# A change to a kernel

A Trainium2 kernel in Tile for eight cores. Each change is traced through the code before it is run; then its result is given, and at the end why.

## The inputs

From the reference program:

~~~python
D_MODEL = 2048
BATCH = 1
SEQ = 256
DEPTH = 2
CHUNK = 64
EPS = 1e-6
N_EVEN = (DEPTH + 1) // 2
N_ODD = DEPTH // 2
GMLP_BLOCK = 128
A_HEADS = 8
A_HEAD_DIM = D_MODEL // 2 // A_HEADS
D_A = A_HEADS * A_HEAD_DIM
POOL_WINDOWS = (2, 4, 8, 16)
B_GROUPS = len(POOL_WINDOWS)
B_GROUP_DIM = D_MODEL // 2 // B_GROUPS
D_B = B_GROUPS * B_GROUP_DIM
C_HEADS = 16
Q_LORA = 512
KV_LORA = 512
NOPE_DIM = 128
ROPE_DIM = 64
V_DIM = 128
ROPE_THETA = 10000.0
Q_BLOCK = 128
D_FF = -(-8 * D_MODEL // (3 * 256)) * 256
kernel_name = "hybrid_gmlp_pool_mla_stream_trunk"
_drawn_inputs = setup_float32
def setup_float32(seed: int = 0) -> dict:
    key = jax.random.key(0)
    ks = jax.random.split(key, 24)
    f32 = jnp.float32
    def w(k, shape, fan_in):
        return jax.random.normal(k, shape, f32) * (fan_in ** -0.5)
    def gain(k, shape):
        return 1.0 + 0.05 * jax.random.normal(k, shape, f32)
    return {
        'x': jax.random.normal(ks[0], (BATCH, SEQ, D_MODEL), f32),
        'g_mix': gain(ks[1], (DEPTH, D_MODEL)),
        'g_ffn': gain(ks[2], (DEPTH, D_MODEL)),
        'g_final': gain(ks[3], (D_MODEL,)),
        'w_in_ab': w(ks[4], (N_EVEN, D_MODEL, 2 * D_A + D_B), D_MODEL),
        'g_v': gain(ks[5], (N_EVEN, D_A)),
        'w_s': w(ks[6], (N_EVEN, A_HEADS, GMLP_BLOCK, GMLP_BLOCK), GMLP_BLOCK),
        'b_s': 1.0 + 0.1 * jax.random.normal(ks[7], (N_EVEN, A_HEADS, GMLP_BLOCK), f32),
        'w_pool': w(ks[8], (N_EVEN, B_GROUPS, B_GROUP_DIM, B_GROUP_DIM), B_GROUP_DIM),
        'pool_scale': 1.0 + 0.1 * jax.random.normal(ks[9], (N_EVEN, D_B), f32),
        'w_out_ab': w(ks[10], (N_EVEN, D_A + D_B, D_MODEL), D_A + D_B),
        'w_in_c': w(ks[11], (N_ODD, D_MODEL, Q_LORA + KV_LORA + ROPE_DIM), D_MODEL),
        'g_cq': gain(ks[12], (N_ODD, Q_LORA)),
        'g_ckv': gain(ks[13], (N_ODD, KV_LORA)),
        'w_uq': w(ks[14], (N_ODD, Q_LORA, C_HEADS * (NOPE_DIM + ROPE_DIM)), Q_LORA),
        'w_ukv': w(ks[15], (N_ODD, KV_LORA, C_HEADS * (NOPE_DIM + V_DIM)), KV_LORA),
        'w_out_c': w(ks[16], (N_ODD, C_HEADS * V_DIM, D_MODEL), C_HEADS * V_DIM),
        'w_gate': w(ks[17], (DEPTH, D_MODEL, D_FF), D_MODEL),
        'w_up': w(ks[18], (DEPTH, D_MODEL, D_FF), D_MODEL),
        'w_down': w(ks[19], (DEPTH, D_FF, D_MODEL), D_FF),
    }
def setup_float32(seed=0):
    import zlib
    import numpy as np
    out = dict(_drawn_inputs(seed))
    spreads = {}
    factors = {'g_v': 3.106, 'g_cq': 8.0, 'g_ckv': 6.845}
    for name, (base, spread) in spreads.items():
        noise = np.random.default_rng([zlib.crc32(name.encode()), seed]).standard_normal(out[name].shape)
        drawn = base * np.exp(spread * noise) if base else spread * noise
        out[name] = __import__('jax').numpy.asarray(drawn.astype(out[name].dtype))
    for name, factor in factors.items():
        out[name] = (out[name] * factor).astype(out[name].dtype)
    return out
def setup_inputs():
    return {k: jnp.asarray(v).astype(jnp.bfloat16) for k, v in setup_float32(0).items()}
~~~

## The kernel

This version passes the check below. Lines that stand in the diff are not repeated here, as marked.

~~~python
import numpy as np
from contextlib import ExitStack
from concourse import mybir
import concourse.bass as bass
BF = mybir.dt.bfloat16
HF = mybir.dt.float16
F32 = mybir.dt.float32
# ... lines 8 to 21 stand in the diff
        "w_s": (None, A8, None, None),
        "b_s": (None, A8, None),
        "w_pool": (None, ("core_a", "core_b"), None, "hbm"),
        "pool_scale": (None, A8),
        "w_out_ab": (None, None, A8),
        "w_uq": (None, None, A8),
        "w_ukv": (None, None, A8),
        "w_out_c": (None, None, A8),
        "w_gate": (None, None, A8),
        "w_up": (None, None, A8),
        "w_down": (None, None, A8),
# ... lines 33 to 39 stand in the diff
            cnt = min(tt + 1, win)
            b[max(0, tt - win + 1):tt + 1, tt] = 1.0 / cnt
            b[tt, tt] -= 1.0
        out[g, :, 0:256] = b[0:128, :]
        out[g, :, 256:384] = b[128:256, 128:256]
    return out
def rope_table():
    pos = np.arange(256, dtype=np.float32)
    inv = (10000.0 ** (-np.arange(0, 64, 2, dtype=np.float32) / 64)).astype(np.float32)
    ang = inv[:, None] * pos[None, :]
    c, s = np.cos(ang), np.sin(ang)
    cos = np.concatenate([c, c, c, c], 0)
    sin = np.concatenate([-s, s, -s, s], 0)
    return np.stack([cos, sin], 1).astype(np.float32)
def kernel(tc, ins, outs):
    nc = tc.nc
    out = outs[0]
    ET = mybir.EngineType
    es = ExitStack()
    with es:
        W = es.enter_context(tc.sbuf_pool(name="w", bufs=1))
        C = es.enter_context(tc.sbuf_pool(name="c", bufs=1))
        T = es.enter_context(tc.sbuf_pool(name="t", bufs=2))
        P = es.enter_context(tc.psum_pool(name="p", bufs=1))
        es.enter_context(tc.manual_schedule(engines={ET.PE, ET.SP, ET.Pool, ET.DVE, ET.Activation}))
        band_d = nc.inline_tensor(band_table().reshape(4 * 128, 384), name="bandtab")
        rope_d = nc.inline_tensor(rope_table().reshape(128, 512), name="ropetab")
# ... lines 67 to 155 stand in the diff
        indm = C.tile([128, 128], BF, name="indm")
        nc.vector.memset(indm[:], 0.0)
        nc.vector.memset(indm[0:1, 0:64], 1.0)
        stats = []
        for i in range(2):
            st = C.tile([128, 256], F32, name=f"stat{i}")
            nc.gpsimd.memset(st[:], 0.0)
            stats.append(st)
        stats = [stats[i % 2] for i in range(5)]
        qr = [C.tile([128, 256], HF, name=f"qr{h}") for h in range(2)]
# ... lines 166 to 172 stand in the diff
        xb = [C.tile([128, 8, 256], HF, name=f"xb{j}", tag=f"xb{j}") for j in range(2)]
        xc = xa
        at = C.tile([128, 4, 256], HF, name="at_tail")
        ap_ = [C.tile([128, 8, 256], HF, name=f"act{i}") for i in range(5)]
        ya = ap_[0:2]
        cbuf = ap_[2]
        vst = C.tile([128, 8, 2], F32, name="vst")
        fst = [C.tile([128, 8, 1], F32, name=f"fst{b}") for b in range(2)]
        cur = {}
        def open_cc(n, shared):
            cm = tc.collective(replica_groups=GROUPS, shared_outs=shared, sems=n)
            cur["cm"] = cm
            cur["cc"] = cm.__enter__()
            cur["i"] = 0
        def close_cc():
            cur["cm"].__exit__(None, None, None)
        def ag(dst, src, pat="R p f -> S p R f", **kw):
            cc = cur["cc"]
            s = cc.sems[cur["i"]]
            cur["i"] += 1
            n = cc.remote_dma_broadcast_einops(dst, src, remote_sem=s, repeat=pat, **kw)
            cc.wait_inc(s, n, acquire=[dst])
        STAT = "R p f -> S (R p) f"
        def mm(o, l, r, st, sp):
            nc.tensor.matmul(o, l, r, start=st, stop=sp, skip_group_check=True)
        epst = C.tile([128, 1], F32, name="epst")
        nc.vector.memset(epst[:], EPS)
        def rsqrt(o, ms, scale=1.0):
            nc.scalar.activation(o, ms, ACTF.Sqrt, bias=epst[:, 0:1], scale=scale)
            nc.vector.reciprocal(o, o)
        def sumsq_row(sqs, nm):
            ps = sm("ss_" + nm)
# ... lines 205 to 218 stand in the diff
                xg = T.tile([128, 256], HF, name="xg_" + nm, tag="xg")
            res = C.tile([128, 256], F32, name="res_" + nm, tag="res", bufs=4)
            nc.vector.tensor_add(res[:], ps, res_old)
            if want_g:
                nc.vector.tensor_scalar_mul(xg[:], res[:], gf[:, gcol_next:gcol_next + 1])
            return res, xg
        def sq_of(res, nm):
# ... lines 226 to 268 stand in the diff
        vsq = C.tile([128, 2, 128], F32, name="vsq", tag="sE")
        zt = C.tile([128, 2, 256], HF, name="zt", tag="sG")
        for b in range(2):
            nc.scalar.activation(vt[:, b, :], pzv[b][:, 256:384], ACTF.Gelu_apprx_tanh, scale=rsc[:, b:b + 1])
            nc.scalar.activation(vsq[:, b, :], vt[:, b, :], ACTF.Square, accum_out=vss[:, b:b + 1])
# ... lines 274 to 281 stand in the diff
            mm(pd[c][:, 0:256], zt[:, 0, c * 128:c * 128 + 128], band[:, 0:256], True, False)
            mm(pd[c][:, 128:256], zt[:, 1, c * 128:c * 128 + 128], band[:, 256:384], False, True)
            nc.vector.tensor_copy(dt_[:, c, :], pd[c][:, 0:256])
        py = gup("py")
# ... lines 286 to 293 stand in the diff
        nc.scalar.activation(ut[:], u1[:], ACTF.Gelu_apprx_tanh)
        vs2 = C.tile([128, 2], F32, name="vs2")
        rsv = C.tile([128, 2], F32, name="rsv")
        nc.vector.reduce_sum(vs2[:], vst[:].rearrange("p r b -> p b r"), axis=AX.X)
        rsqrt(rsv[:], vs2[:], 1.0 / 1024)
        pmix = gup("pmix")
        for b in range(2):
            nc.vector.tensor_scalar_mul(vh_[:, b, :], vt[:, b, :], rsv[:, b:b + 1])
            mm(pmix[:, b * 128:b * 128 + 128], vh_[:, b, :], wst[:], True, True)
# ... lines 303 to 321 stand in the diff
                sq.append(sq_of(res[:], f"{nm}{j}"))
            return rr, sq
        def send_stat(sq, stat, nm):
# ... lines 325 to 341 stand in the diff
                    if i == 5:
                        mm(p[:, 0:256], wmix[:, kt, :], x2[j][:, r, :], j == 0 and r == 0, last)
                    else:
                        mm(p[:, 0:256], wg[:, kt, i * 128:i * 128 + 128], x2[j][:, r, :], j == 0 and r == 0, last)
                        mm(p[:, 256:512], wu[:, kt, i * 128:i * 128 + 128], x2[j][:, r, :], False, last)
            def finish(i, rs):
                p = pairs[i]
                if i == 5:
                    tt = T.tile([128, 256], F32, name=f"tt{nm}", tag="tt", bufs=1)
                    nc.vector.tensor_mul(tt[:], p[:, 0:256], rs[:])
                    uu = T.tile([64, 256], F32, name=f"uu{nm}", tag="uu", bufs=1)
                    nc.scalar.copy(uu[:], tt[64:128, :])
                    sg = T.tile([64, 256], F32, name=f"sgt{nm}", tag="sgt", bufs=1)
                    nc.scalar.activation(sg[:], tt[0:64, :], ACTF.Silu)
                    ta = T.tile([64, 256], HF, name=f"ta{nm}", tag="ta", bufs=1)
                    nc.vector.tensor_mul(ta[:], sg[:], uu[:])
                    ag(at[:], ta[:], "R (p q) f -> S (R p) q f", sizes={"q": 4})
                else:
                    tg = T.tile([128, 2, 256], HF, name=f"tg{nm}{i}", tag="tg", bufs=2)
                    nc.vector.tensor_mul(tg[:], p[:].rearrange("p (a t) -> p a t", a=2), rs[:].unsqueeze(1).to_broadcast([128, 2, 256]))
                    sg = T.tile([128, 256], HF, name=f"sg{nm}{i}", tag="sg", bufs=2)
                    nc.scalar.activation(sg[:], tg[:, 0, :], ACTF.Silu)
# ... lines 364 to 393 stand in the diff
        load_wd(1, wd1)
        w_qq = W.tile([128, 2, 4, 128], BF, name="w_qq", tag="wmix")
        w_qr, w_qs = w_qq[:, 0], w_qq[:, 1]
        uqh = w_uq[:].rearrange("p k (h n) -> p k h n", h=2)
        for h in range(2):
            nc.vector.tensor_copy(w_qr[:, :, h * 64:h * 64 + 64], uqh[:, :, h, 128:192])
            nc.vector.tensor_copy(w_qs[:, :, h * 64:h * 64 + 32], uqh[:, :, h, 160:192])
            nc.vector.tensor_copy(w_qs[:, :, h * 64 + 32:h * 64 + 64], uqh[:, :, h, 128:160])
        nc.vector.tensor_copy(w_kr[:, :, 64:96], w_kr[:, :, 32:64])
        nc.vector.tensor_copy(w_kr[:, :, 96:128], w_kr[:, :, 0:32])
        send_stat(sq2, stats[2], "2")
        pc = acc("pc")
        pk = gup("pkr")
        for j in range(2):
            for r in range(8):
# ... lines 409 to 438 stand in the diff
        pqr = gup("pqr")
        for h in range(2):
            for k in range(4):
                mm(pqk[h][:, 0:256], w_uq[:, k, 192 * h:192 * h + 128], cbuf[:, k, :], k == 0, k == 3)
            for k in range(4):
                mm(pqk[h][:, 256:512], w_ukv[:, k, 256 * h:256 * h + 128], cbuf[:, 4 + k, :], False, k == 3)
            if h == 0:
                for k in range(4):
# ... lines 447 to 459 stand in the diff
                vv = w_ukv[:, k, :].rearrange("p (h n) -> p h n", h=2)[:, :, 128:256]
                mm(pv[b][:, 0:256], cbuf[:, 4 + k, b * 128:b * 128 + 128], vv, k == 0, k == 3)
# ... lines 462 to 480 stand in the diff
                nk = 128 * (qb + 1)
                o0 = 256 * qb
                s = pS[h][:, o0:o0 + nk]
                qs = slice(qb * 128, qb * 128 + 128)
                mm(s, qn[h][:, qs], kn[h][:, 0:nk], qb == 0, False)
                mm(s, qr[h][:, qs], kr[:, 0:nk], False, False)
                mm(pS[h][:, o0 + nk - 64:o0 + nk], indm[:], negt[:], False, True)
        ptile = [C.tile([128, 3, 128], HF, name=f"ptile{h}") for h in range(2)]
        mx = C.tile([128, 4], F32, name="mx")
        nm_ = C.tile([128, 4], F32, name="nmx")
        ssum = C.tile([128, 4], F32, name="ssum")
        rinv = C.tile([128, 4], F32, name="rinv")
        pts = [None, None]
        for h in range(2):
            for qb in range(2):
                nk = 128 * (qb + 1)
                i = 2 * h + qb
# ... lines 498 to 505 stand in the diff
            for k in range(3):
                nc.tensor.transpose(pT[:, 128 * k:128 * k + 128], ptile[h][:, k, :], eyeh[:])
            pts[h] = C.tile([128, 384], HF, name=f"pts{h}")
            nc.vector.tensor_copy(pts[h][:], pT[:, 0:384])
            po = acc(f"po{h}")
            vh = slice(128 * h, 128 * h + 128)
            mm(po[:, 0:256], vb[:, 0, vh], pts[h][:, 0:256], True, False)
            mm(po[:, 128:256], vb[:, 1, vh], pts[h][:, 256:384], False, True)
            ob = C.tile([128, 256], HF, name=f"ob{h}")
# ... lines 515 to 522 stand in the diff
        for j in range(2):
            nc.gpsimd.tensor_copy(rhi[:, j, :], rx3[j][:])
            nc.gpsimd.tensor_tensor(rlo[:, j, :], rx3[j][:], rhi[:, j, :], ALU.subtract)
        pf = [acc(f"pf{b}") for b in range(2)]
        for b in range(2):
            tb = slice(b * 128, b * 128 + 128)
            n = 0
            for j in range(2):
                for part in (rhi, rlo):
                    mm(pf[b][:, j * 128:j * 128 + 128], part[:, j, tb], eyeb[:], n == 0, False)
                    n += 1
            for n, (kt, r) in enumerate(at_l):
                mm(pf[b][:, 0:256], r[:, tb], wd1[:, kt, :], False, n == 43)
            xo = T.tile([128, 256], HF, name=f"xo{b}", tag="xg")
            fss = C.tile([128, 1], F32, name=f"fss{b}")
            fsq = T.tile([128, 256], F32, name=f"fsq{b}", tag="tt", bufs=1)
            nc.vector.tensor_mul(xo[:], pf[b][:, 0:256], gfin[:])
            ag(xa[b][:], xo[:])
            nc.scalar.activation(fsq[:], pf[b][:, 0:256], ACTF.Square, accum_out=fss[:])
            ag(fst[b][:], fss[:])
            frs = C.tile([128, 1], F32, name=f"frs{b}")
# ... lines 544 to 549 stand in the diff
~~~

## The check

Each version is built for the chip and then run in the instruction-level simulator with its race detector on. The run must end, and the outputs must be finite and agree with the reference within bounds. A version can fail by a data race, a semaphore race, a deadlock, NaN or inf, wrong values, a read of memory that it has not written, or a refusal by the build. The simulator fills memory that was never written with NaN and refuses most reads of bytes that still belong to an earlier tile. Tile gives a tile its slot at its first write; tiles of one tag take their slots in the order in which the code first writes them, while other ready work may be reordered; a deadlock over slots is found when the kernel is built.

## Change 1, to the kernel above

~~~diff
--- before.py
+++ after.py
@@ -8,14 +8,13 @@
 ALU = mybir.AluOpType
 ACTF = mybir.ActivationFunctionType
 AX = mybir.AxisListType
+BACKLOG = 2.6
 A8 = ("core_a", "core_b", "hbm")
 GROUPS = [list(range(8))]
 EPS = 1e-6
 WINDOWS = (2, 4, 8, 16)
 def input_shard_spec():
     return {
-        "x": (None, None, A8),
-        "g_mix": (None, A8),
         "g_ffn": (None, A8),
         "g_final": (A8,),
         "g_v": (None, A8),
@@ -33,7 +32,7 @@
     }
 def band_table():
     t = np.arange(256)
-    out = np.zeros((4, 128, 384), np.float32)
+    out = np.zeros((4, 128, 384), np.float16)
     for g, win in enumerate(WINDOWS):
         b = np.zeros((256, 256), np.float32)
         for tt in t:
@@ -67,89 +66,114 @@
         eye_d = nc.inline_tensor(np.eye(128, dtype=np.float32), name="eyetab")
         pid = nc.sync.partition_id()
         vpid = nc.vector.partition_id()
-        def acc(nm):
-            return P.tile([128, 512], F32, name=nm, tag="acc", bufs=3)
-        def gup(nm):
-            return P.tile([128, 512], F32, name=nm, tag="gu", bufs=3)
+        def gup(nm, dt=F32):
+            return P.tile([128, 512 if dt == F32 else 1024], dt, name=nm, tag="gu", bufs=6)
+        acc = gup
         def sm(nm, dt=F32):
             return P.tile([128, 512 if dt == F32 else 1024], dt, name=nm, tag="sm", bufs=2)
-        xin = C.tile([128, 2, 256], BF, name="xin")
-        nc.sync.dma_start(out=xin[:], in_=ins["x"][0].rearrange("(b p) f -> p b f", p=128))
+        SYNC = mybir.DependencyInfo(mybir.DependencyClass.Sync, mybir.DependencyReason.DATA)
+        queue = []
+        def ld(o, i, cost):
+            d = nc.sync.dma_start(out=o, in_=i)
+            queue.append((d, cost))
+            total = 0.0
+            for prev, c in reversed(queue):
+                total += c
+                if total > BACKLOG:
+                    if prev is not d:
+                        tc.add_manual_dep(d.ins, prev.ins.name, SYNC)
+                    break
+            return d
+        w8 = W.tile([128, 16, 256], BF, name="xinw", tag="w_oc")
+        xin = w8[:].rearrange("p k n -> p (k n)").rearrange("p (b f) -> p b f", b=2)
+        for b in range(2):
+            ld(xin[:, b, :], ins["x"][0, b * 128:b * 128 + 128, :], 1.45)
         eye = C.tile([128, 128], F32, name="eye")
         eyeb = C.tile([128, 128], BF, name="eyeb")
-        gb = C.tile([128, 20], BF, name="gb")
-        gf = C.tile([128, 20], F32, name="gf")
+        gr = C.tile([32, 128], BF, name="gr")
+        gf = C.tile([128, 32], F32, name="gf")
+        apid = nc.scalar.partition_id()
         nc.scalar.dma_start(out=eye[:], in_=eye_d[:, :])
-        nc.scalar.dma_start(out=gb[:, 0:4].rearrange("p (l j) -> p l j", l=2), in_=ins["g_mix"].rearrange("l (j p) -> p l j", p=128))
-        nc.scalar.dma_start(out=gb[:, 4:8].rearrange("p (l j) -> p l j", l=2), in_=ins["g_ffn"].rearrange("l (j p) -> p l j", p=128))
-        nc.scalar.dma_start(out=gb[:, 8:9], in_=ins["g_v"].rearrange("o p -> p o"))
-        nc.scalar.dma_start(out=gb[:, 9:10], in_=ins["pool_scale"].rearrange("o p -> p o"))
-        nc.scalar.dma_start(out=gb[:, 10:14], in_=ins["g_cq"].rearrange("o (k p) -> p (o k)", p=128))
-        nc.scalar.dma_start(out=gb[:, 14:18], in_=ins["g_ckv"].rearrange("o (k p) -> p (o k)", p=128))
+        nc.scalar.dma_start(out=gr[0:16, :], in_=ins["g_mix"][0].rearrange("(j p) -> j p", p=128))
+        nc.scalar.dma_start(out=gr[16:18, :], in_=ins["g_mix"][1, bass.ds(apid * 256, 256)].rearrange("(j p) -> j p", p=128))
+        nc.scalar.dma_start(out=gr[18:22, :], in_=ins["g_ffn"][:, :].rearrange("l (j p) -> (l j) p", p=128))
+        nc.scalar.dma_start(out=gr[22:23, :], in_=ins["g_v"][:, :])
+        nc.scalar.dma_start(out=gr[23:24, :], in_=ins["pool_scale"][:, :])
+        nc.scalar.dma_start(out=gr[24:28, :], in_=ins["g_cq"][0].rearrange("(k p) -> k p", p=128))
+        nc.scalar.dma_start(out=gr[28:32, :], in_=ins["g_ckv"][0].rearrange("(k p) -> k p", p=128))
+        G_MIX1, G_FFN, G_V, G_POOL, G_C = 16, 18, 22, 23, 24
         ws_in = C.tile([128, 128], BF, name="ws_in")
         nc.scalar.dma_start(out=ws_in[:], in_=ins["w_s"][0, 0])
         bsb = C.tile([128, 128], BF, name="bsb")
         nc.scalar.dma_start(out=bsb[:], in_=ins["b_s"][0, 0:1, :].to_broadcast([128, 128]))
-        gfin = C.tile([128, 256], BF, name="gfin")
-        nc.scalar.dma_start(out=gfin[:], in_=ins["g_final"][:].unsqueeze(0).to_broadcast([128, 256]))
+        band = C.tile([128, 384], HF, name="band")
+        nc.scalar.dma_start(out=band[:], in_=band_d[bass.ds((apid // 2) * 128, 128), :])
         wp = C.tile([128, 2, 128], BF, name="wp")
         nc.scalar.dma_start(out=wp[:], in_=ins["w_pool"][0, 0].rearrange("(k p) n -> p k n", p=128))
-        ropet = C.tile([128, 2, 256], F32, name="ropet")
-        nc.scalar.dma_start(out=ropet[:].rearrange("p a t -> p (a t)"), in_=rope_d[:, :])
         s1 = W.tile([128, 24 * 512], BF, name="s1", tag="s1")
         w_in = s1[:, 0:8192].rearrange("p (k n) -> p k n", k=16)
         w_oab = s1[:, 8192:12288].rearrange("p (k n) -> p k n", k=16)
         winab = ins["w_in_ab"][0].rearrange("(k p) n -> p k n", p=128)
-        for kk in range(0, 16, 8):
-            nc.sync.dma_start(out=w_in[:, kk:kk + 8, 0:256], in_=winab[:, kk:kk + 8, bass.ds(2048 + (pid // 2) * 256, 256)])
-            nc.sync.dma_start(out=w_in[:, kk:kk + 8, 256:384], in_=winab[:, kk:kk + 8, bass.ds(1024 + pid * 128, 128)])
-        for kk in range(0, 16, 8):
-            nc.sync.dma_start(out=w_in[:, kk:kk + 8, 384:512], in_=winab[:, kk:kk + 8, bass.ds(pid * 128, 128)])
-        bandf = W.tile([128, 384], F32, name="bandf", tag="w_c")
-        nc.sync.dma_start(out=bandf[:], in_=band_d[bass.ds((pid // 2) * 128, 128), :])
-        nc.sync.dma_start(out=w_oab, in_=ins["w_out_ab"][0].rearrange("(k p) n -> p k n", p=128))
+        for kk in range(0, 16, 4):
+            ld(w_in[:, kk:kk + 4, 0:256], winab[:, kk:kk + 4, bass.ds(2048 + (pid // 2) * 256, 256)], 0.8)
+            ld(w_in[:, kk:kk + 4, 256:384], winab[:, kk:kk + 4, bass.ds(1024 + pid * 128, 128)], 0.75)
+        for kk in range(0, 16, 4):
+            ld(w_in[:, kk:kk + 4, 384:512], winab[:, kk:kk + 4, bass.ds(pid * 128, 128)], 0.75)
+        xown = C.tile([128, 2, 256], BF, name="xown")
+        ld(xown[:], ins["x"][0, :, bass.ds(pid * 256, 256)].rearrange("(b p) f -> p b f", p=128), 0.3)
+        oab4 = ins["w_out_ab"][0].rearrange("(k p) n -> p k n", p=128)
+        for kk in (8, 12, 0, 4):
+            ld(w_oab[:, kk:kk + 4, :], oab4[:, kk:kk + 4, :], 0.8)
         def load_gu(layer):
             wg = W.tile([128, 16, 704], BF, name=f"wg{layer}", tag="wg")
             wu = W.tile([128, 16, 704], BF, name=f"wu{layer}", tag="wu")
             g4 = ins["w_gate"][layer].rearrange("(k p) n -> p k n", p=128)
             u4 = ins["w_up"][layer].rearrange("(k p) n -> p k n", p=128)
-            for kk in range(0, 16, 8):
-                nc.sync.dma_start(out=wg[:, kk:kk + 8, :], in_=g4[:, kk:kk + 8, :])
-                nc.sync.dma_start(out=wu[:, kk:kk + 8, :], in_=u4[:, kk:kk + 8, :])
+            for j in range(2):
+                for r in range(8):
+                    kt = 2 * r + j
+                    ld(wg[:, kt, :], g4[:, kt, :], 0.55)
+                    ld(wu[:, kt, :], u4[:, kt, :], 0.55)
             return wg, wu
         def load_wd(layer, wd):
             src = ins["w_down"][layer].rearrange("(r f) n -> r f n", r=8)
+            for i in range(5):
+                for h in range(2):
+                    ld(wd[:, 4 + 8 * i + 4 * h:8 + 8 * i + 4 * h, :], src[4 * h:4 * h + 4, 128 * i:128 * i + 128, :].rearrange("r p n -> p r n"), 0.8)
             for r in range(8):
-                nc.sync.dma_start(out=wd[16 * r:16 * r + 16, 0:4, :], in_=src[r, 640:704, :].rearrange("(p q) n -> p q n", q=4))
-            for i in range(5):
-                nc.sync.dma_start(out=wd[:, 4 + 8 * i:12 + 8 * i, :], in_=src[:, 128 * i:128 * i + 128, :].rearrange("r p n -> p r n"))
+                ld(wd[16 * r:16 * r + 16, 0:4, :], src[r, 640:704, :].rearrange("(p q) n -> p q n", q=4), 0.2)
         wg0, wu0 = load_gu(0)
         wd0 = W.tile([128, 44, 256], BF, name="wd0")
         load_wd(0, wd0)
-        w_c = W.tile([128, 16, 128], BF, name="w_c", tag="w_c")
+        w_c = W.tile([128, 16, 128], BF, name="w_c")
         w_kr = W.tile([128, 16, 128], BF, name="w_kr")
         winc = ins["w_in_c"][0].rearrange("(k p) n -> p k n", p=128)
-        nc.sync.dma_start(out=w_c[:], in_=winc[:, :, bass.ds(pid * 128, 128)])
-        nc.sync.dma_start(out=w_kr[:, :, 0:64], in_=winc[:, :, 1024:1088])
+        for kk in range(0, 16, 8):
+            ld(w_c[:, kk:kk + 8, :], winc[:, kk:kk + 8, bass.ds(pid * 128, 128)], 0.8)
+            ld(w_kr[:, kk:kk + 8, 0:64], winc[:, kk:kk + 8, 1024:1088], 0.7)
         w_uq = W.tile([128, 4, 384], BF, name="w_uq")
-        nc.sync.dma_start(out=w_uq[:], in_=ins["w_uq"][0].rearrange("(k p) n -> p k n", p=128))
+        ld(w_uq[:], ins["w_uq"][0].rearrange("(k p) n -> p k n", p=128), 1.2)
         w_ukv = W.tile([128, 4, 512], BF, name="w_ukv")
-        nc.sync.dma_start(out=w_ukv[:], in_=ins["w_ukv"][0].rearrange("(k p) n -> p k n", p=128))
-        w_oc = W.tile([128, 16, 256], BF, name="w_oc")
-        nc.sync.dma_start(out=w_oc[:], in_=ins["w_out_c"][0].rearrange("(k p) n -> p k n", p=128))
+        ld(w_ukv[:], ins["w_ukv"][0].rearrange("(k p) n -> p k n", p=128), 1.5)
+        ropet = C.tile([128, 2, 256], F32, name="ropet")
+        ld(ropet[:].rearrange("p a t -> p (a t)"), rope_d[:, :], 0.8)
+        gfin = C.tile([128, 256], BF, name="gfin")
+        ld(gfin[:], ins["g_final"][:].unsqueeze(0).to_broadcast([128, 256]), 0.2)
         nc.vector.tensor_copy(eyeb[:], eye[:])
-        nc.vector.tensor_copy(gf[:, 0:18], gb[:, 0:18])
+        pgr = sm("pgr", BF)
+        nc.tensor.transpose(pgr[:, 0:32], gr[:], eyeb[0:32, 0:32])
+        nc.vector.tensor_copy(gf[:], pgr[:, 0:32])
+        onesf = C.tile([128, 128], F32, name="onesf")
+        nc.vector.memset(onesf[:], 1.0)
         onesb = C.tile([128, 128], BF, name="onesb")
         nc.vector.memset(onesb[:], 1.0)
-        onesD = C.tile([128, 128], F32, name="onesD")
+        onesD = C.tile([128, 1], F32, name="onesD")
         nc.vector.memset(onesD[:], 1.0 / 2048)
-        indq = C.tile([128, 128], F32, name="indq")
-        indk = C.tile([128, 128], F32, name="indk")
-        nc.vector.memset(indk[:], 0.0)
-        nc.vector.memset(indk[0:8, :], 1.0 / 512)
-        nc.vector.memset(indk[0:4, :], 0.0)
-        nc.vector.memset(indq[:], 0.0)
-        nc.vector.memset(indq[0:4, :], 1.0 / 512)
+        indc = C.tile([128, 2], F32, name="indc")
+        nc.vector.memset(indc[:], 0.0)
+        nc.vector.memset(indc[0:8, 1:2], 1.0 / 512)
+        nc.vector.memset(indc[0:4, 1:2], 0.0)
+        nc.vector.memset(indc[0:4, 0:1], 1.0 / 512)
         negt = C.tile([128, 64], BF, name="negt")
         nc.vector.memset(negt[:], 0.0)
         nc.vector.memset(negt[0:1, :], -1.0e30)
@@ -166,7 +190,7 @@
         for h in range(2):
             nc.gpsimd.memset(qr[h][:], 0.0)
         gsel = C.tile([128, 1], F32, name="gsel")
-        nc.vector.tensor_copy(gsel[:], gf[:, bass.ds(vpid + 10, 1)])
+        nc.vector.tensor_copy(gsel[:], gf[:, bass.ds(vpid + G_C, 1)])
         eyeh = C.tile([128, 128], HF, name="eyeh")
         nc.vector.tensor_copy(eyeh[:], eye[:])
         xa = [C.tile([128, 8, 256], HF, name=f"xa{j}") for j in range(2)]
@@ -205,14 +229,28 @@
             for j, s in enumerate(sqs):
                 mm(ps[:, 0:256], onesb[:], s, j == 0, j == len(sqs) - 1)
             row = T.tile([1, 256], F32, name="row_" + nm, tag="row")
-            nc.scalar.copy(row[:], ps[0:1, 0:256])
+            nc.vector.tensor_copy(row[:], ps[0:1, 0:256])
             return row
-        def rs_row(stat, ones, nm):
-            ps = sm("rs_" + nm)
-            mm(ps[:, 0:256], ones[:], stat[:], True, True)
-            rs = C.tile([128, 256], F32, name="rsr_" + nm, tag="rsr", bufs=3)
-            rsqrt(rs[:], ps[:, 0:256])
+        def col_ms(stat, rhs, n, nm):
+            ps = sm("col_" + nm)
+            for b in range(2):
+                for i in range(n):
+                    mm(ps[:, 2 * i + b:2 * i + b + 1], stat[:, b * 128:b * 128 + 128], rhs[:, i:i + 1], b == 0 and i == 0, b == 1 and i == n - 1)
+            return ps
+        def bcast_row(col, nm):
+            dg = T.tile([128, 2, 128], F32, name="dg_" + nm, tag="dg", bufs=1)
+            pr = sm("row_" + nm)
+            for b in range(2):
+                nc.vector.tensor_scalar_mul(dg[:, b, :], eye[:], col[:, b:b + 1])
+                mm(pr[:, b * 128:b * 128 + 128], onesf[:], dg[:, b, :], b == 0, b == 1)
+            rs = C.tile([128, 256], F32, name="rsr_" + nm, tag="rsr", bufs=2)
+            nc.scalar.copy(rs[:], pr[:, 0:256])
             return rs
+        def rs_row(stat, nm):
+            ps = col_ms(stat, onesD, 1, nm)
+            rc = C.tile([128, 2], F32, name="rc_" + nm)
+            rsqrt(rc[:], ps[:, 0:2])
+            return bcast_row(rc, nm)
         def new_x(ps, res_old, gcol_next, nm, want_g=True):
             xg = None
             if want_g:
@@ -226,43 +264,31 @@
             sq = T.tile([128, 256], BF, name="sq_" + nm, tag="sq", bufs=4)
             nc.scalar.activation(sq[:], res, ACTF.Square)
             return sq
-        open_cc(22, [t[:] for t in (*xa, *xb, at, *ap_, vst, stats[0], stats[1])])
-        ptr = sm("xtr", BF)
-        res0 = C.tile([128, 2, 256], F32, name="res0", tag="sA")
-        for j in range(2):
-            for b in range(2):
-                nc.tensor.transpose(ptr[:, j * 256 + b * 128:j * 256 + b * 128 + 128], xin[:, b, j * 128:j * 128 + 128], eyeb[:])
-        sqs = []
-        for j in range(2):
-            xg = T.tile([128, 256], HF, name=f"xg_0{j}", tag="xg")
-            nc.vector.tensor_scalar_mul(xg[:], ptr[:, j * 256:j * 256 + 256], gf[:, j:j + 1])
-            ag(xa[j][:], xg[:])
-        for j in range(2):
-            nc.scalar.copy(res0[:, j, :], ptr[:, j * 256:j * 256 + 256])
-            sqs.append(sq_of(res0[:, j, :], f"0{j}"))
-        row = sumsq_row([s[:] for s in sqs], "0")
-        ag(stats[0][0:8, :], row[:], STAT)
+        open_cc(19, [t[:] for t in (*xa, *xb, at, *ap_, vst, stats[0], stats[1])])
+        xss = C.tile([128, 2], F32, name="xss")
+        sqx = W.tile([128, 2048], BF, name="sqx", tag="w_c")
+        for b in range(2):
+            nc.scalar.activation(sqx[:], xin[:, b, :], ACTF.Square, accum_out=xss[:, b:b + 1])
+        for q in range(4):
+            ptx = gup(f"ptx{q}", BF)
+            for k in range(4):
+                for b in range(2):
+                    kt = 4 * q + k
+                    nc.tensor.transpose(ptx[:, k * 256 + b * 128:k * 256 + b * 128 + 128], xin[:, b, kt * 128:kt * 128 + 128], eyeb[:])
+            for k in range(4):
+                kt = 4 * q + k
+                nc.vector.tensor_scalar_mul(xa[kt % 2][:, kt // 2, :], ptx[:, k * 256:k * 256 + 256], gf[:, kt:kt + 1])
+        rsc = C.tile([128, 2], F32, name="rsc")
+        rsqrt(rsc[:], xss[:], 1.0 / 2048)
         pws = sm("wst", BF)
         nc.tensor.transpose(pws[:, 0:128], ws_in[:], eyeb[:])
         wst = C.tile([128, 128], BF, name="wst")
         nc.vector.tensor_copy(wst[:], pws[:, 0:128])
         nc.vector.memset(wst[64:128, 0:64], 0.0)
-        band = C.tile([128, 384], HF, name="band")
-        nc.vector.tensor_copy(band[:], bandf[:])
-        def kts(x2):
-            for j in range(2):
-                for r in range(8):
-                    yield 2 * r + j, x2[j][:, r, :]
         pzv = [gup(f"pzv{b}") for b in range(2)]
-        for n, (kt, xt) in enumerate(kts(xa)):
+        for kt in range(16):
             for b in range(2):
-                mm(pzv[b][:, 0:384], xt[:, b * 128:b * 128 + 128], w_in[:, kt, 0:384], n == 0, n == 15)
-        rsr = rs_row(stats[0], onesD, "0")
-        pcol = sm("pcol")
-        for b in range(2):
-            mm(pcol[:, b:b + 1], stats[0][:, b * 128:b * 128 + 128], onesD[:, 0:1], True, True)
-        rsc = C.tile([128, 2], F32, name="rsc")
-        rsqrt(rsc[:], pcol[:, 0:2])
+                mm(pzv[b][:, 0:384], xa[kt % 2][:, kt // 2, b * 128:b * 128 + 128], w_in[:, kt, 0:384], kt == 0, kt == 15)
         vt = C.tile([128, 2, 128], F32, name="vt")
         vh_ = C.tile([128, 2, 128], HF, name="vh_")
         vss = C.tile([128, 2], F32, name="vss")
@@ -274,8 +300,14 @@
             nc.vector.tensor_scalar_mul(zt[:, b, :], pzv[b][:, 0:256], rsc[:, b:b + 1])
         ag(vst[:], vss[:])
         pu = acc("pu")
-        for n, (kt, xt) in enumerate(kts(xa)):
-            mm(pu[:, 0:256], w_in[:, kt, 384:512], xt, n == 0, n == 15)
+        for kt in range(16):
+            mm(pu[:, 0:256], w_in[:, kt, 384:512], xa[kt % 2][:, kt // 2, :], kt == 0, kt == 15)
+        rsr = bcast_row(rsc, "0")
+        ptr = sm("xtr", BF)
+        res0 = C.tile([128, 2, 256], F32, name="res0", tag="sA")
+        for j in range(2):
+            for b in range(2):
+                nc.tensor.transpose(ptr[:, j * 256 + b * 128:j * 256 + b * 128 + 128], xown[:, b, j * 128:j * 128 + 128], eyeb[:])
         pd = [acc(f"pd{c}") for c in range(2)]
         dt_ = C.tile([128, 2, 256], HF, name="dt", tag="sH")
         for c in range(2):
@@ -286,8 +318,9 @@
         for c in range(2):
             mm(py[:, 0:256], wp[:, c, :], dt_[:, c, :], c == 0, c == 1)
         yt = C.tile([128, 256], HF, name="yt")
-        nc.vector.tensor_scalar_mul(yt[:], py[:, 0:256], gf[:, 9:10])
+        nc.vector.tensor_scalar_mul(yt[:], py[:, 0:256], gf[:, G_POOL:G_POOL + 1])
         ag(ya[1][:], yt[:])
+        nc.vector.tensor_copy(res0[:].rearrange("p j t -> p (j t)"), ptr[:, 0:512])
         u1 = C.tile([128, 256], F32, name="u1", tag="sB")
         ut = C.tile([128, 256], F32, name="ut", tag="sC")
         nc.vector.tensor_mul(u1[:], pu[:, 0:256], rsr[:])
@@ -303,19 +336,19 @@
         mg = C.tile([128, 2, 128], F32, name="mg", tag="sD")
         atile = C.tile([128, 256], HF, name="atile")
         for b in range(2):
-            nc.vector.scalar_tensor_tensor(mg[:, b, :], pmix[:, b * 128:b * 128 + 128], gf[:, 8:9], bsb[:], ALU.mult, ALU.add)
+            nc.vector.scalar_tensor_tensor(mg[:, b, :], pmix[:, b * 128:b * 128 + 128], gf[:, G_V:G_V + 1], bsb[:], ALU.mult, ALU.add)
         nc.vector.tensor_mul(atile[:], mg[:].rearrange("p b t -> p (b t)"), ut[:])
         ag(ya[0][:], atile[:])
-        def project(tiles, res_old, gcol, dst, stat, nm):
+        def project(last, early, res_old, gcol, dst, nm):
             pm = [acc(f"pm{nm}{j}") for j in range(2)]
-            first, last = tiles
+            early = early or []
             for j in range(2):
-                for n, (w, r) in enumerate(first):
+                for n, (w, r) in enumerate(early):
                     mm(pm[j][:, 0:256], w[:, j * 128:j * 128 + 128], r, n == 0, False)
             rr, sq = [], []
             for j in range(2):
                 for n, (w, r) in enumerate(last):
-                    mm(pm[j][:, 0:256], w[:, j * 128:j * 128 + 128], r, False, n == len(last) - 1)
+                    mm(pm[j][:, 0:256], w[:, j * 128:j * 128 + 128], r, n == 0 and not early, n == len(last) - 1)
                 res, xg = new_x(pm[j][:, 0:256], res_old[j], gcol + j, f"{nm}{j}")
                 ag(dst[j][:], xg[:])
                 rr.append(res)
@@ -325,17 +358,16 @@
             row = sumsq_row([s[:] for s in sq], nm)
             ag(stat[0:8, :], row[:], STAT)
         rx1, sq1 = project(
-            ([(w_oab[:, 8 + r, :], ya[1][:, r, :]) for r in range(8)], [(w_oab[:, r, :], ya[0][:, r, :]) for r in range(8)]),
-            [res0[:, j, :] for j in range(2)], 4, xb, stats[1], "1")
+            [(w_oab[:, r, :], ya[0][:, r, :]) for r in range(8)], [(w_oab[:, 8 + r, :], ya[1][:, r, :]) for r in range(8)],
+            [res0[:, j, :] for j in range(2)], G_FFN, xb, "1")
         def ffn_up(layer, wg, wu, x2, sq, stat, nm):
             wmix = W.tile([128, 16, 128], BF, name=f"wmix{layer}", tag="wmix")
-            nc.vector.tensor_copy(wmix[:, :, 0:64], wg[:, :, 640:704])
-            nc.vector.tensor_copy(wmix[:, :, 64:128], wu[:, :, 640:704])
-            pairs = {}
+            pairs = [gup(f"pg{nm}{i}") for i in range(6)]
             def half(i, j):
-                if i not in pairs:
-                    pairs[i] = gup(f"pg{nm}{i}")
                 p = pairs[i]
+                if i == 5:
+                    for src, c in ((wg, 0), (wu, 64)):
+                        nc.vector.tensor_copy(wmix[:, j:16:2, c:c + 64], src[:, j:16:2, 640:704])
                 for r in range(8):
                     kt = 2 * r + j
                     last = j == 1 and r == 7
@@ -364,30 +396,21 @@
                     ta = T.tile([128, 256], HF, name=f"a{nm}{i}", tag="a", bufs=2)
                     nc.vector.tensor_mul(ta[:], sg[:], tg[:, 1, :])
                     ag(ap_[i][:], ta[:])
-            half(5, 0)
-            half(0, 0)
-            send_stat(sq, stat, nm)
-            half(5, 1)
-            rs = rs_row(stat, onesD, nm)
-            finish(5, rs)
-            half(0, 1)
-            finish(0, rs)
-            for i in range(1, 5):
+            for i in range(6):
                 half(i, 0)
+                if i == 1:
+                    send_stat(sq, stat, nm)
+            rs = rs_row(stat, nm)
+            for i in range(6):
                 half(i, 1)
                 finish(i, rs)
         ffn_up(0, wg0, wu0, xb, sq1, stats[1], "f0")
-        def act_tiles():
-            for q in range(4):
-                yield q, at[:, q, :]
-            for i in range(5):
-                for r in range(8):
-                    yield 4 + 8 * i + r, ap_[i][:, r, :]
-        at_l = list(act_tiles())
-        rx2, sq2 = project(
-            ([], [(wd0[:, kt, :], r) for kt, r in at_l]) if False else
-            ([(wd0[:, kt, :], r) for kt, r in at_l[:12]], [(wd0[:, kt, :], r) for kt, r in at_l[12:]]),
-            [r[:] for r in rx1], 2, xc, stats[2], "2")
+        at_l = [(4 + 8 * i + r, ap_[i][:, r, :]) for i in range(5) for r in range(8)] + [(q, at[:, q, :]) for q in range(4)]
+        rx2, sq2 = project([(wd0[:, kt, :], r) for kt, r in at_l], None, [r[:] for r in rx1], G_MIX1, xc, "2")
+        w_oc = W.tile([128, 16, 256], BF, name="w_oc", tag="w_oc")
+        oc4 = ins["w_out_c"][0].rearrange("(k p) n -> p k n", p=128)
+        for kk in range(0, 16, 4):
+            ld(w_oc[:, kk:kk + 4, :], oc4[:, kk:kk + 4, :], 0.8)
         wg1, wu1 = load_gu(1)
         s1b = W.tile([128, 24 * 512], BF, name="s1b", tag="s1")
         wd1 = s1b[:, 0:44 * 256].rearrange("p (k n) -> p k n", k=44)
@@ -409,30 +432,30 @@
                 mm(pc[:, 0:256], w_c[:, 2 * r + j, :], xc[j][:, r, :], j == 0 and r == 0, j == 1 and r == 7)
             for r in range(8):
                 mm(pk[:, 0:256], w_kr[:, 2 * r + j, :], xc[j][:, r, :], j == 0 and r == 0, j == 1 and r == 7)
-        rs2 = rs_row(stats[2], onesD, "2")
-        ct = C.tile([128, 256], F32, name="ct")
         ctb = C.tile([128, 256], HF, name="ctb")
-        nc.vector.tensor_mul(ct[:], pc[:, 0:256], rs2[:])
-        nc.vector.tensor_scalar_mul(ctb[:], ct[:], gsel[:, 0:1])
+        nc.vector.tensor_scalar_mul(ctb[:], pc[:, 0:256], gsel[:, 0:1])
+        sqc = sq_of(pc[:, 0:256], "c")
         close_cc()
         open_cc(17, [t[:] for t in (stats[3], *xa, stats[4], at, *ap_, *xb, *fst)])
         ag(cbuf[:], ctb[:])
-        sqc = sq_of(ct[:], "c")
         send_stat([sqc], stats[3], "c")
+        pms2 = col_ms(stats[2], onesD, 1, "2")
+        rc2 = C.tile([128, 2], F32, name="rc2")
+        e2 = C.tile([128, 2], F32, name="e2")
+        nc.vector.tensor_scalar(e2[:], pms2[:, 0:2], EPS, EPS, ALU.add, ALU.mult)
+        rsqrt(rc2[:], pms2[:, 0:2])
+        rs2 = bcast_row(rc2, "2")
         tcs = C.tile([128, 2, 256], F32, name="tcs", tag="sA")
-        for a in range(2):
-            nc.vector.tensor_mul(tcs[:, a, :], ropet[:, a, :], rs2[:])
         kt1 = C.tile([64, 256], F32, name="kt1", tag="sB")
         kt2 = C.tile([64, 256], F32, name="kt2", tag="sC")
         kr = C.tile([128, 256], HF, name="kr")
+        for a in range(2):
+            nc.vector.tensor_mul(tcs[:, a, :], ropet[:, a, :], rs2[:])
         nc.vector.tensor_mul(kt1[:], pk[0:64, 0:256], tcs[0:64, 0, :])
         nc.vector.tensor_mul(kt2[:], pk[64:128, 0:256], tcs[64:128, 1, :])
         nc.vector.tensor_add(kr[0:64, :], kt1[:], kt2[:])
         nc.vector.tensor_add(kr[64:128, :], kt1[:], kt2[:])
-        def up(ps, wfn, base):
-            for k in range(4):
-                mm(ps, wfn(k), cbuf[:, base + k, :], k == 0, k == 3)
-        pqn, pkn = [None, None], [None, None]
+        SM = 192 ** -0.5
         qn = [C.tile([128, 256], HF, name=f"qn{h}") for h in range(2)]
         kn = [C.tile([128, 256], HF, name=f"kn{h}") for h in range(2)]
         pqk = [gup(f"pqk{h}") for h in range(2)]
@@ -447,13 +470,16 @@
                     mm(pqr[:, 0:256], w_qr[:, k, :], cbuf[:, k, :], k == 0, k == 3)
                 for k in range(4):
                     mm(pqr[:, 256:512], w_qs[:, k, :], cbuf[:, k, :], False, k == 3)
-                rsq = rs_row(stats[3], indq, "q")
-                rsk = rs_row(stats[3], indk, "k")
-                pkc = sm("pkc")
-                for b in range(2):
-                    mm(pkc[:, b:b + 1], stats[3][:, b * 128:b * 128 + 128], indk[:, 0:1], True, True)
-                rskc = C.tile([128, 2], F32, name="rskc")
-                rsqrt(rskc[:], pkc[:, 0:2])
+        pms = col_ms(stats[3], indc, 2, "c")
+        rsn = C.tile([128, 4], F32, name="rsn")
+        for i in range(2):
+            nc.vector.tensor_add(rsn[:, 2 * i:2 * i + 2], pms[:, 2 * i:2 * i + 2], e2[:])
+        nc.scalar.activation(rsn[:], rsn[:], ACTF.Sqrt)
+        nc.vector.reciprocal(rsn[:], rsn[:])
+        qsc = C.tile([128, 2, 2], F32, name="qsc")
+        nc.vector.tensor_scalar_mul(qsc[:, 0, :], rsn[:, 0:2], SM)
+        nc.vector.tensor_scalar_mul(qsc[:, 1, :], rsn[:, 0:2], -SM)
+        rsk = bcast_row(rsn[:, 2:4], "k")
         pv = [acc(f"pv{b}") for b in range(2)]
         for b in range(2):
             for k in range(4):
@@ -462,19 +488,17 @@
         vb = C.tile([128, 2, 256], HF, name="vb")
         q1 = C.tile([128, 256], F32, name="q1", tag="sD")
         q2 = C.tile([128, 256], F32, name="q2", tag="sE")
-        q3 = C.tile([128, 256], F32, name="q3", tag="sF")
-        nc.vector.tensor_mul(qn[0][:], pqk[0][:, 0:256], rsq[:])
-        nc.vector.tensor_mul(kn[0][:], pqk[0][:, 256:512], rsk[:])
+        nc.scalar.copy(qn[0][:], pqk[0][:, 0:256])
         nc.vector.tensor_mul(q1[:], pqr[:, 0:256], ropet[:, 0, :])
         nc.vector.tensor_mul(q2[:], pqr[:, 256:512], ropet[:, 1, :])
-        nc.vector.tensor_add(q3[:], q1[:], q2[:])
         for h in range(2):
-            nc.vector.tensor_mul(qr[h][64 * h:64 * h + 64, :], q3[64 * h:64 * h + 64, :], rsq[64 * h:64 * h + 64, :])
-        nc.vector.tensor_mul(qn[1][:], pqk[1][:, 0:256], rsq[:])
+            hs = slice(64 * h, 64 * h + 64)
+            nc.vector.tensor_add(qr[h][hs, :], q1[hs, :], q2[hs, :])
+        nc.vector.tensor_mul(kn[0][:], pqk[0][:, 256:512], rsk[:])
+        nc.scalar.copy(qn[1][:], pqk[1][:, 0:256])
         nc.vector.tensor_mul(kn[1][:], pqk[1][:, 256:512], rsk[:])
         for b in range(2):
-            nc.scalar.activation(vb[:, b, :], pv[b][:, 0:256], ACTF.Copy, scale=rskc[:, b:b + 1])
-        SM = 192 ** -0.5
+            nc.scalar.activation(vb[:, b, :], pv[b][:, 0:256], ACTF.Copy, scale=rsn[:, 2 + b:3 + b])
         pS = [gup(f"pS{h}") for h in range(2)]
         for h in range(2):
             for qb in range(2):
@@ -498,8 +522,8 @@
                 s = pS[h][:, 256 * qb:256 * qb + nk]
                 pt = ptile[h][:, qb:2 * qb + 1, :].rearrange("p a t -> p (a t)")
                 nc.vector.reduce_max(mx[:, i:i + 1], s, axis=AX.X)
-                nc.vector.tensor_scalar_mul(nm_[:, i:i + 1], mx[:, i:i + 1], -SM)
-                nc.scalar.activation(pt, s, ACTF.Exp, bias=nm_[:, i:i + 1], scale=SM, accum_out=ssum[:, i:i + 1])
+                nc.vector.tensor_mul(nm_[:, i:i + 1], mx[:, i:i + 1], qsc[:, 1, qb:qb + 1])
+                nc.scalar.activation(pt, s, ACTF.Exp, bias=nm_[:, i:i + 1], scale=qsc[:, 0, qb:qb + 1], accum_out=ssum[:, i:i + 1])
                 nc.vector.reciprocal(rinv[:, i:i + 1], ssum[:, i:i + 1])
                 nc.vector.tensor_scalar_mul(pt, pt, rinv[:, i:i + 1])
             pT = sm(f"pT{h}", HF)
@@ -515,8 +539,8 @@
             nc.scalar.copy(ob[:], po[:, 0:256])
             ag(ya[h][:], ob[:])
         rx3, sq3 = project(
-            ([(w_oc[:, 2 * r, :], ya[0][:, r, :]) for r in range(8)], [(w_oc[:, 2 * r + 1, :], ya[1][:, r, :]) for r in range(8)]),
-            [r[:] for r in rx2], 6, xb, stats[4], "3")
+            [(w_oc[:, 2 * r + 1, :], ya[1][:, r, :]) for r in range(8)], [(w_oc[:, 2 * r, :], ya[0][:, r, :]) for r in range(8)],
+            [r[:] for r in rx2], G_FFN + 2, xb, "3")
         ffn_up(1, wg1, wu1, xb, sq3, stats[4], "f1")
         rhi = C.tile([128, 2, 256], BF, name="rhi", tag="sG")
         rlo = C.tile([128, 2, 256], BF, name="rlo", tag="sH")
@@ -544,6 +568,9 @@
             nc.vector.reduce_sum(frs[:], fst[b][:].rearrange("p r o -> p (r o)"), axis=AX.X)
             rsqrt(frs[:], frs[:], 1.0 / 2048)
             yo = C.tile([128, 2048], BF, name=f"yo{b}", tag=f"xb{b}")
-            nc.vector.tensor_scalar_mul(yo[:], xa[b][:].rearrange("p r f -> p (r f)"), frs[:])
-            nc.sync.dma_start(out=out[0, b * 128:b * 128 + 128, :], in_=yo[:])
+            xaf = xa[b][:].rearrange("p r f -> p (r f)")
+            nc.vector.tensor_scalar_mul(yo[:, 0:1024], xaf[:, 0:1024], frs[:])
+            nc.sync.dma_start(out=out[0, b * 128:b * 128 + 128, 0:1024], in_=yo[:, 0:1024])
+            nc.scalar.activation(yo[:, 1024:2048], xaf[:, 1024:2048], ACTF.Copy, scale=frs[:, 0:1])
+            nc.scalar.dma_start(out=out[0, b * 128:b * 128 + 128, 1024:2048], in_=yo[:, 1024:2048])
         close_cc()
~~~

### Trace

1. Inventory, in diff order.
- Specs: `x` and `g_mix` lose their shard entries; `band_table` becomes float16.
- PSUM: `acc = gup`, tag "gu" with 6 slots, "sm" with 2, so 8 banks.
- `ld` on the SP queue with manual dependencies; `xin` becomes a view of `w8` (tag "w_oc").
- Gains: `gr` [32,128] is transposed into `gf` [128,32], with new column constants.
- `band` is loaded directly; `bandf` is gone. `w_c` loses its explicit `tag="w_c"`.
- `onesf`, `onesD` [128,1], `indc`; `col_ms`, `bcast_row`, `rs_row`.
- Layer 0: `sqx` (pool W, tag "w_c"), `xss`, `ptx`, a local fill of `xa`, `xown`; semaphores 22 to 19.
- `project`, `ffn_up` and the order of `at_l` are rearranged; `w_oc` is loaded late.
- Attention: unnormalised `cbuf`, `e2`, `rsn`, `qsc`; output split over SP and ACT queues.

2. Gains. Rows written: 0-15, 16-17, 18-21, 22, 23, 24-27, 28-31, which is all 32. `pgr[:, 0:32]` is the transpose with `eyeb[0:32, 0:32]`, and `eyeb` is copied from `eye` just above it. Column 18 + 2l + j is `g_ffn`, used as `G_FFN` and `G_FFN + 2`; `gsel` reads 24 + core, at most 31. Every column has a writer.

3. `x` and the view. `w8` holds 16·256·2 = 8192 bytes per partition; `xin` needs 2·2048·2 = 8192. Unsharded `x` gives each core 2048 columns, and `xown` takes columns pid·256 to pid·256+255. The later `w_oc` shares tag "w_oc", bufs 1: its first write stands after `project(... "2")`, while the last reads of `xin` are the squares and `ptx` transposes. In code order `w8` comes first, so that reuse is sound in direction.

4. Do the six "gu" slots hold? `ptx0..3` fill four and `pzv0,1` two; `pu` needs `ptx0`, which is read by the gain multiplies earlier on DVE. `ffn_up` first writes `pg0..pg5` in order, six slots, with `pm` tiles already read by `new_x`. The statistics inside use "sm". In attention `pc, pk, pqk0, pqk1, pqr, pv0` are six; `pv1` takes `pc`, read by `ctb` and `sqc`. The two "sm" slots: `row_0`, then `xtr`, read at `tensor_copy(res0...)` before `ss_1` is needed. No cycle in PSUM.

5. Accumulation flags. In `col_ms` only b=0, i=0 starts the bank; later columns find cleared bits and overwrite. The PSUM page of the Trainium skill states that a start clears the bits of the whole bank and that a write without it overwrites where they are clear. `bcast_row` is alike: b=0 starts, b=1 writes columns 128-255. In `half(i, 0)` only r=0 of j=0 starts, and the six pairs are in six banks. Those values stand.

6. The SBUF tag "w_c". Before, `bandf` was loaded first under tag "w_c", and `w_c = W.tile(..., name="w_c", tag="w_c")` followed. Now the lines are `w_c = W.tile([128, 16, 128], BF, name="w_c")` and, much later, `sqx = W.tile([128, 2048], BF, name="sqx", tag="w_c")`. What tag has `w_c` without the argument? The default is the variable name; here variable and name are both `w_c`. Names such as `stat0`/`stat1`, made through one variable `st` in a bufs=1 pool and both alive, suggest the name counts when given; either reading yields "w_c". Both are 4096 bytes per partition, and pool W has `bufs=1`, so they contend for one slot.

7. Order of first writes. `ld(w_c[:, kk:kk + 8, :], ...)` stands in the load section, before `open_cc(19, ...)`. The first write of `sqx` is `activation(sqx[:], xin[:, b, :], ACTF.Square, accum_out=xss...)`, after `open_cc`. So `w_c` takes the slot and `sqx` must await its release.

8. When is `w_c` released? Its last reader is `mm(pc[:, 0:256], w_c[:, 2 * r + j, :], xc[j][:, r, :], ...)` in the second layer. That reads `xc`, written by `project(... "2")`. Backwards: `act` tiles, `xb`, `project "1"`, then `ya`. `ya[1]` comes from `zt`, scaled by `rsc`; `rsc` comes from `rsqrt(rsc[:], xss[:], ...)`; `xss` is the accumulator output of the very activation that writes `sqx`.

9. Could anything break the loop? ACT is under `manual_schedule`, so the first `sqx` activation is met before the Gelu and all later ACT work. Even with free ordering, the data path `sqx` write, `xss`, `rsc`, `zt`, `ya`, `xb`, `xc`, `pc`, release of `w_c` is a chain of true dependencies ending where it began. Could `sqx` go first instead? Tiles of one tag are first written in code order, and `w_c` comes first there. The suspicion becomes a finding: a slot cycle, found at build.

10. Remaining places. Semaphores: removed `ag` calls are two for `xa` and one for `stats[0]`, so 22 − 3 = 19. The norm algebra: ct = pc·rs2, and its rms scaling gives pc / sqrt(mean(pc²) + EPS·(ms2 + EPS)), which `e2` computes. `qsc` carries the query factor and ±SM into `Exp`; it is positive, so the maximum of raw scores serves. `vb` uses `rsn[:, 2 + b:3 + b]`, the key column. The `qr` halves start both inputs at 64h, in one quadrant.

11. More local checks. `project`: with `early` empty, `n == 0 and not early` starts the bank; `at_l` has 40 + 4 = 44 entries, and `n == 43` ends it in `pf`. `wmix[:, j:16:2, ...]` is filled for each j before its reads at kt = 2r + j. The output halves have separate writers and queues.

12. Weighing. Numbers, gains, PSUM slots and semaphore counts come out right. The one fault is certain under the default tag: `sqx` waits on a slot held by `w_c` until work that needs `xss`. It precedes any simulated arithmetic, so the forecast is a deadlock found when the slots are assigned. The residual doubt is whether an omitted tag really resolves to "w_c".

Verdict before the run: it deadlocks (chance of passing: 12 in 100).

### Result

The version deadlocked.

~~~text
concourse.bass_interp.DeadlockException: Deadlock detected!
Tile sqx_275 (needed by I-276, InstActivation from kernel.py::271) is waiting for a slot of tag 'w_c' of pool 'w' (bufs=1); all of that tag's slots are held by w_c_209.
Tile w_oc_868 (needed by I-869, InstDMACopy from kernel.py::77) is waiting for a slot of tag 'w_oc' (without tag= or offset=, a tile's tag is its name) of pool 'w' (bufs=1); all of that tag's slots are held by xinw_112.
If the tiles on a line above must be live at the same time, raise bufs= for their tag or give some of them another tag.
Core 0, ins I-277, InstActivation from kernel.py::271 deadlocked waiting for instruction I-276, InstActivation from kernel.py::271 to complete in instruction I-277
Core 0, ins I-331, InstActivation from kernel.py::225 deadlocked waiting for instruction I-276, InstActivation from kernel.py::271 to complete in instruction I-331
Core 0, ins I-331, InstActivation from kernel.py::225 deadlocked waiting for instruction I-277, InstActivation from kernel.py::271 to complete in instruction I-331
Core 0, ins I-332, InstReciprocal from kernel.py::226 deadlocked waiting for instruction I-331, InstActivation from kernel.py::225 to complete in instruction I-332
Core 0, ins I-336, InstTensorCopy from kernel.py::286 deadlocked waiting for instruction I-332, InstReciprocal from kernel.py::226 to start in instruction I-336
Core 0, ins I-337, InstMemset from kernel.py::287 deadlocked waiting for instruction I-336, InstTensorCopy from kernel.py::286 to complete in instruction I-337
Core 0, ins I-377, InstActivation from kernel.py::298 deadlocked waiting for instruction I-332, InstReciprocal from kernel.py::226 to complete in instruction I-377
Core 0, ins I-377, InstActivation from kernel.py::298 deadlocked waiting for instruction I-331, InstActivation from kernel.py::225 to start in instruction I-377
[cut]
~~~

## Trying a fix

Steps 6 to 9 found this fault: `sqx_275`, needed by I-276, waits for the `w_c` slot held by `w_c_209`. The second line, `w_oc_868` behind `xinw_112`, follows because the unfinished squares read `xin`. The repair must give `sqx` a slot that frees earlier.

~~~diff
--- before.py
+++ after.py
@@ -267,5 +267,5 @@
         open_cc(19, [t[:] for t in (*xa, *xb, at, *ap_, vst, stats[0], stats[1])])
         xss = C.tile([128, 2], F32, name="xss")
-        sqx = W.tile([128, 2048], BF, name="sqx", tag="w_c")
+        sqx = W.tile([128, 2048], BF, name="sqx", tag="wmix")
         for b in range(2):
             nc.scalar.activation(sqx[:], xin[:, b, :], ACTF.Square, accum_out=xss[:, b:b + 1])
~~~

`sqx` is the first tile written under `wmix`; `wmix0`, `w_qq` and `wmix1` follow it. Its two squares need only `x`, so the loop is gone, and finishing them also lets `xinw` be released. Both shapes take 4096 bytes per partition, so the space total does not grow. The remaining risk is a second fault that the deadlock hid, in the new loads, collectives or norm arithmetic. Chance of passing: 80 in 100.

The patched version passed the check.

The run confirms that the deadlock over slots is gone and that the version agrees with the reference in the simulator; it was not run on a chip. The patch cures the fault: `sqx` still shares a slot of 4096 bytes, now ahead of `wmix0`. Given up is only that the first write of `wmix0` must wait for the two squares. `w_oc` still waits for `xinw`, harmlessly.

## Why change 1 failed

The rule that decides the case is in the message: "without tag= or offset=, a tile's tag is its name". Removing `tag="w_c"` from `w_c` therefore changed nothing.

What protected these lines before was the order of use. The tag's first holder was `bandf`, read early by `tensor_copy(band[:], bandf[:])`, and `w_c` came second with no later tile behind it. The change put a tile needed early behind one that is held until the second layer.

On a chip. The build stops while the instructions are being ordered, so no program exists and nothing reaches a chip.

The trace in hindsight. The forecast was right, and by the true cause. Steps 6 to 8 decided it.

Step 4 is false in a name: "before `ss_1` is needed". The first `sumsq_row` is called from `ffn_up(0, ..., "f0")` through `send_stat(sq, stat, nm)`, so the tile is `ss_f0`; the slot argument is unaffected. The other counts hold: 22 − 3 = 19 semaphores, 40 + 4 = 44 tiles, 4096 bytes.

Step 6's "The default is the variable name" is not the rule that the message gives, which is the tile's name. Both are `w_c` here, as that step says, so its finding stands and the doubt of step 12 is settled. The reuse that step 3 called sound in direction is in the message too, but only downstream; the patched version keeps it and passes.

To carry over. When a scratch tile borrows a tag, find every tile of that tag, including a tile with neither `tag=` nor `offset=` whose name is that tag. Where the tiles written earlier hold all the slots, check whether the last use of the one whose slot is needed depends on any instruction that must wait for the scratch tile. Here the dependence ran through `xss`, the other output of the instruction that writes `sqx`, and not through the contents of `sqx`.
